# A change to a kernel

A Trainium2 kernel in raw Bass. Each change is traced through the code before it is run; then its result is given, and at the end why.

## The inputs

From the reference program:

~~~python
D_MODEL = 1024
BATCH = 1
SEQ = 512
DEPTH = 1
GRID_W = 64
CTX_LEN = 256
FF_HALF = 2816
F_GROUPS = 4
F_GROUP_DIM = 128
F_WIDTH = F_GROUPS * F_GROUP_DIM
M_HEADS = 4
M_HEAD_DIM = 256
M_WIDTH = M_HEADS * M_HEAD_DIM
CONV_K = 3
CHUNK = 128
N_ADA = 9
EPS = 1e-6
COL_F = 0
COL_Q = COL_F + F_WIDTH
COL_K = COL_Q + M_WIDTH
COL_V = COL_K + M_WIDTH
COL_O = COL_V + M_WIDTH
COL_GATES = COL_O + M_WIDTH
COL_BR = COL_GATES + 4 * M_HEADS
IN_WIDTH = COL_BR + 2 * D_MODEL
DN_HEADS = 8
DN_HEAD_DIM = 128
DN_DIM = DN_HEADS * DN_HEAD_DIM
DN_CHUNK = 64
CONV_WIDTH = 4
SGU_GROUPS = 8
SGU_GROUP_DIM = 128
SGU_DIM = SGU_GROUPS * SGU_GROUP_DIM
SGU_CHUNK = 128
N_GROUPS = 4
EXPERTS_PER_GROUP = 4
N_EXPERTS = N_GROUPS * EXPERTS_PER_GROUP
TOP_K_IN_GROUP = 2
EXPERT_FF = 256
DEEPNORM_ALPHA = (2.0 * DEPTH) ** 0.25
DEEPNORM_BETA = (8.0 * DEPTH) ** -0.25
LN_EPS = 1e-5
NORM_EPS = 1e-6
PROJ_SIZES = (3 * DN_DIM, DN_DIM, DN_HEADS, DN_HEADS, 2 * SGU_DIM, D_MODEL, D_MODEL)
def setup_inputs(seed=0):
    out = dict(first_inputs(seed))
    for name, value in second_inputs(seed + 1).items():
        if name != "x":
            out[name + "_2"] = value
    return out
def setup_inputs(seed=0):
    import zlib
    import numpy as np
    out = dict(_drawn_inputs(seed))
    spreads = {}
    factors = {'conv_b': 36.957,
     'head_g': 2.782,
     'sgu_ln_g_2': 5.486,
     'sgu_ln_b_2': 30.532,
     'router_group_b_2': 6.702,
     'router_expert_b_2': 29.398,
     'ln2_b_2': 2.851,
     'dn_norm_g_2': 2.803,
     'spatial_b_2': 2.76}
    for name, (base, spread) in spreads.items():
        noise = np.random.default_rng([zlib.crc32(name.encode()), seed]).standard_normal(out[name].shape)
        drawn = base * np.exp(spread * noise) if base else spread * noise
        out[name] = __import__('jax').numpy.asarray(drawn.astype(out[name].dtype))
    for name, factor in factors.items():
        out[name] = (out[name] * factor).astype(out[name].dtype)
    return out
~~~

## The kernel

This version passes the check below. Parts that the changes do not touch are left out, as marked.

~~~python
import contextlib
import numpy as np
import concourse.bass as bass
from concourse import mybir
F32 = mybir.dt.float32
F32R = mybir.dt.float32r
ALU = mybir.AluOpType
ACT = mybir.ActivationFunctionType
ds = bass.ds
P = 128
D = 1024
KT = D // P
T = 512
TC = 256
W = T + TC
# ... lines 16 to 19 left out
DH = 256
# ... lines 21 to 32 left out
RING_RAW, RING_W = 6, 6
ALPHA = 2.0 ** 0.25
# ... lines 35 to 40 left out
TMP = CONST + 4608
MAIN = TMP + 5 * W * 4 + 1024
# ... lines 43 to 47 left out
PARAM_AT = {}
_at = 0
for _n, _s in PARAM_SIZES:
    PARAM_AT[_n] = _at
# ... lines 52 to 59 left out
START = {}
# ... lines 61 to 67 left out
class Stage:
    def __init__(self, e, name):
        self.e, self.nc, self.name, self.used = e, e.nc, name, []
    def sem(self, name):
        s = self.nc.alloc_semaphore(f"{self.name}_{name}")
        self.used.append(s)
        return s
    def sb(self, name, shape, offset, dt=F32):
        size = int(np.prod(shape[1:])) * 4
        assert offset + size <= LIMIT, (self.name, name, offset + size - LIMIT)
        return self.nc.alloc_sbuf_tensor_at(f"{self.name}_{name}", shape, dt, offset=offset)
# ... lines 79 to 154 left out
def pe_feature_major(e, p, kt, ntile, xh, xl, ctx, between=None, ready=None, half=None):
    done = None
    order = [(n, k) for k in range(kt) for n in range(ntile)] if ready is not None else \
# ... lines 158 to 175 left out
def pe_token_major(e, p, ncol, xh, xl, ctx):
    done = None
    for t in range(NCH + (NCC if ctx else 0)):
        bank = e.bank[2 * p + t // 2] if t < NCH else e.bank[4 + p]
        out = bank[:, (t % 2) * ncol:(t % 2 + 1) * ncol]
        for k in range(KT):
            col = slice(k * ncol, (k + 1) * ncol)
            tok = slice(t * P, (t + 1) * P)
# ... lines 184 to 187 left out
def parts_of(w):
    return [(slice(0, T), 0)] + ([(slice(T, W), 1)] if w == W else [])
NSTRIP = 4
SLOT = 2 * P
EARLY = 9
PER_STEP = 3
class Conditioning:
    def __init__(self, e):
        self.e, self.st = e, Stage(e, "cond")
        self.SC = self.st.sb("sc", [P, KT, 32], MAIN + 141312)
        self.PS = self.st.sb("ps", [P, 2], MAIN + 142336)
        self.ring = [self.st.sb(f"ring{r}", [P, KT * SLOT], MAIN + r * 8192) for r in range(PER_STEP)]
        self.part = [self.st.sb(f"part{r}", [P, SLOT], TMP + 4 * W * 4 + r * SLOT * 4) for r in range(4)]
        self.landed = [self.st.sem(f"landed{r}") for r in range(PER_STEP)]
        self.used, self.parted, self.turned, self.mixed, self.chain = (
            self.st.sem(n) for n in ("used", "parted", "turned", "mixed", "chain"))
        self.steps = (ADA * D // SLOT - EARLY) // PER_STEP
        assert EARLY + PER_STEP * self.steps == ADA * D // SLOT
    def product(self, out, w):
        for k in range(KT):
            q = 32 * (k % NSTRIP)
            last = self.e.nc.tensor.matmul(out[q:q + 32, :], self.SC[:, k, :], w[:, k * SLOT:(k + 1) * SLOT],
                                           start=k < NSTRIP, stop=k >= KT - NSTRIP)
        return last
    def turn(self, out, part):
        for t in range(2):
            last = self.e.nc.tensor.matmul(out[:, 2 * t:2 * t + 2], part[:, t * P:(t + 1) * P], self.PS[:, :],
                                           start=True, stop=True)
        return last
    def shift(self, n0, n, src):
        at = PARAM_AT["b_ada"] + 2 * n0
        return self.e.nc.vector.tensor_tensor(
            self.e.mods[:, 2 * n0:2 * (n0 + n), :], src.rearrange("p (m s) -> p m s", s=2),
            self.e.params[:, at:at + 2 * n].unsqueeze(2).to_broadcast([P, 2 * n, 2]), ALU.add)
    def gains(self, before, after):
        e, V = self.e, self.e.nc.vector
        for s in range(2):
            for j in before:
                at, g = (3 * j + 1) * KT, PARAM_AT["norm_g"] + 2 * j * KT
                last = V.scalar_tensor_tensor(e.gs[:, j, :, s], e.mods[:, at:at + KT, s], 1.0, e.params[:, g:g + KT],
                                              ALU.add, ALU.mult)
            for j in after:
                at, g = (3 * j + 2) * KT, PARAM_AT["norm_g"] + (2 * j + 1) * KT
# ... lines 231 to 236 stand in the diff
        for r in range(PER_STEP):
            if i > 1:
                sp.wait_ge(self.used, PER_STEP * (i - 2) + r + 1)
            sp.dma_start(self.ring[r][:, :], self.e.dram["w_ada"][EARLY + PER_STEP * (i - 1) + r]
                         ).then_inc(self.landed[r], 16)
    def pe(self, pe, i):
        if i > 1:
            pe.wait_ge(self.parted, PER_STEP * (i - 1))
            for r in range(PER_STEP):
                n = PER_STEP * (i - 2) + r
                last = self.turn(self.e.bank[7][:, SLOT + 4 * r:SLOT + 4 * r + 4], self.part[n % 4])
            last.then_inc(self.turned, 1)
        if i <= self.steps:
            for r in range(PER_STEP):
                pe.wait_ge(self.landed[r], 16 * i)
                if i > 1 and r == PER_STEP - 1:
                    pe.wait_ge(self.mixed, i - 1)
                self.product(self.out(r), self.ring[r]).then_inc(self.used, 1)
    def act(self, act, i):
        if i <= self.steps:
            for r in range(PER_STEP):
                n = PER_STEP * (i - 1) + r
                act.wait_ge(self.used, PER_STEP * i)
                if n >= 4:
                    act.wait_ge(self.turned, (n - 4) // PER_STEP + 1)
                self.e.nc.scalar.activation(self.part[n % 4][:, :], self.out(r), ACT.Copy).then_inc(self.parted, 1)
    def dve(self, dve, i):
        if i > 1:
            dve.wait_ge(self.turned, i - 1)
            self.shift(EARLY + PER_STEP * (i - 2), PER_STEP, self.e.bank[7][:, SLOT:SLOT + 4 * PER_STEP]
                       ).then_inc(self.mixed, 1)
        if i > self.steps:
            dve.wait_ge(self.mixed, self.steps)
            self.gains((1, 2), (0, 1, 2)).then_inc(self.chain, 1)
class FirstNorm:
    def __init__(self, e, uh, ul):
        self.e, self.uh, self.ul = e, uh, ul
        e.cond = Conditioning(e)
        self.st = st = Stage(e, "n1")
        self.ada = [st.sb(f"ada{r}", [P, KT * SLOT], MAIN + 24576 + r * 8192) for r in range(EARLY)]
        self.part = [st.sb(f"part{r}", [P, SLOT], MAIN + 98304 + r * SLOT * 4) for r in range(EARLY)]
        self.x = st.sb("x", [P, KT, W], MAIN)
        self.sq = [st.sb(f"sq{r}", [P, W], TMP + r * W * 4) for r in range(2)]
        self.acc, self.rstd = st.sb("acc", [P, W], TMP + 2 * W * 4), st.sb("rstd", [P, W], TMP + 4 * W * 4)
        self.t = [st.sb(f"t{r}", [P, W], TMP + r * W * 4) for r in range(4)]
        self.landed = [st.sem(f"landed{r}") for r in range(EARLY)]
        self.x_in = [st.sem(f"x_in{h}") for h in range(2)]
        (self.params_in, self.used, self.parted, self.turned, self.silu, self.consts_set, self.chain, self.squared,
         self.summed, self.mean_ready, self.std_ready, self.rstd_ready, self.scaled, self.gains_set, self.normed,
# ... lines 286 to 291 stand in the diff
        e = self.e
        sp.dma_start(e.params[:, :], e.dram["params"]).then_inc(self.params_in, 16)
        sp.dma_start(e.ident[:, :], e.dram["ident"]).then_inc(self.params_in, 16)
        sp.dma_start(e.cond.PS[:, :], e.dram["strip_sel"]).then_inc(self.params_in, 16)
# ... lines 296 to 334 stand in the diff
            nc.scalar.activation(e.whi[p][:, :], e.raw[p][:, :], ACT.Copy).then_inc(e.w_hi, 1)
        act.wait_ge(self.params_in, 48)
        act.wait_ge(self.consts_set, 1)
        for s, n in enumerate(("c", "c_ctx")):
            at = PARAM_AT[n]
            nc.scalar.activation(e.cond.SC[:, :, s], e.params[:, at:at + KT], ACT.Silu).then_inc(self.silu, 1)
        for k in range(KT):
            act.wait_ge(self.x_in[2 * k // KT], 16)
            if k >= 2:
                act.wait_ge(self.summed, k - 1)
            nc.scalar.activation(self.sq[k % 2][:, :], self.x[:, k, :], ACT.Square).then_inc(self.squared, 1)
        act.wait_ge(self.mean_ready, 1)
        for c, s in parts_of(W):
# ... lines 348 to 358 stand in the diff
            for c, s in parts_of(W):
                last = nc.scalar.activation(self.t[k % 4][:, c], self.x[:, k, c], ACT.Identity,
                                            scale=e.gs[:, 0, k, s:s + 1], bias=e.mods[:, k, s:s + 1])
# ... lines 362 to 368 stand in the diff
        nc, e = self.e.nc, self.e
        V = nc.vector
        def low(p):
            dve.wait_ge(e.w_hi, p + 1)
            V.tensor_tensor(e.wlo[p][:, :], e.raw[p][:, :], e.whi[p][:, :].bitcast(F32), ALU.subtract
                            ).then_inc(e.w_split, 1)
        V.memset(e.one_col[:, :], 1.0)
# ... lines 376 to 378 left out
        V.memset(e.cond.SC[:, :, :], 0.0)
# ... lines 380 to 382 left out
            if k == 0:
                V.tensor_copy(self.acc[:, :], self.sq[0][:, :]).then_inc(self.summed, 1)
            else:
                dve.wait_ge(self.summed, k)
                V.tensor_tensor(self.acc[:, :], self.acc[:, :], self.sq[k % 2][:, :], ALU.add).then_inc(self.summed, 1)
# ... lines 388 to 408 stand in the diff
        self.e, self.squares = e, squares
        if squares:
            self.sq = [st.sb(f"run_sq{r}", [P, w], TMP + r * W * 4) for r in range(2)]
            self.squared = st.sem("run_squared")
        self.acc = st.sb("run_acc", [P, w], TMP + 4 * W * 4)
        self.summed = st.sem("run_summed")
# ... lines 415 to 428 left out
class NormFront:
    def __init__(self, e, name, w, y, uh, ul, seg, acc=None, post=None, pre=None, rstd=None, store=None):
        self.e, self.st, self.w, self.y, self.uh, self.ul = e, Stage(e, name), w, y, uh, ul
        self.acc, self.post, self.pre, self.store, self.rstd = acc, post, pre, store, rstd
        self.after = e.summed if e.block is not None else None
# ... lines 434 to 436 left out
        self.mean_ready, self.std_ready, self.rstd_ready, self.scaled, self.added, self.squared, self.sq_summed, \
            self.normed, self.hi_ready, self.lo_ready, self.kept, self.stored = (self.st.sem(n) for n in (
                "mean_ready", "std_ready", "rstd_ready", "scaled", "added", "squared", "sq_summed", "normed",
                "hi_ready", "lo_ready", "kept", "stored"))
    def r(self, n, s):
        if self.rstd is not None:
            return self.rstd[:, slice(T, W) if s else slice(0, T)]
        bank = self.e.bank[(4, 6)[n] + s]
# ... lines 445 to 457 left out
    def pe(self, pe):
# ... lines 459 to 466 left out
        if self.pre is not None:
            pe.wait_ge(self.std_ready, 1)
# ... lines 469 to 474 left out
    def act(self, act):
        nc, e = self.e.nc, self.e
        def root(n):
            for c, s in parts_of(self.w):
                last = nc.scalar.activation(self.r(n, s), self.r(n, s), ACT.Sqrt, bias=e.eps[:, 0:1])
            last.then_inc(self.std_ready, 1)
# ... lines 481 to 502 left out
    def dve(self, dve):
        nc, e, y = self.e.nc, self.e, self.y
        def scale(k, gain, j, done, n):
            for c, s in parts_of(self.w):
                last = nc.vector.scalar_tensor_tensor(self.t(k, s, n), y[:, k, c], gain[:, j, k, s:s + 1], self.r(n, s),
                                                      ALU.mult, ALU.mult)
            last.then_inc(done, 1)
        def invert(n):
            dve.wait_ge(self.std_ready, n + 1)
# ... lines 512 to 515 left out
        if self.post is not None:
# ... lines 517 to 521 left out
            for k in range(KT):
# ... lines 523 to 528 left out
                dve.wait_ge(self.scaled, k + 1)
# ... lines 530 to 558 left out
def ffn(e, name, up, down, w, htiles, uh, ul, y, hid_at, front=None, late_load=None, cond=None):
    st = Stage(e, name)
# ... lines 561 to 565 left out
    silu_ready, hi_ready, lo_ready, loaded = (st.sem(n) for n in ("silu_ready", "hi_ready", "lo_ready", "loaded"))
# ... lines 567 to 572 left out
    with block_of(e) as block:
        @block.sync
        def _(sp):
            if front is not None:
                front.sp(sp)
            fed = sp_span[0]
            if cond is not None:
                for i in range(1, cond.steps + 1):
                    feed_sp(e, sp, (fed, fed + 1))
                    if i == 1:
                        sp.wait_ge(front.normed, KT)
                    fed += 1
                    cond.sp(sp, i)
# ... lines 586 to 595 left out
        def _(pe):
            if front is not None:
                front.pe(pe)
            for half in range(2):
                def up_slot(nm, i, p, g, ih, gh, ready=None):
                    pe_slot_begin(e, pe, g)
                    pe_feature_major(e, p, KT, 2, uh, ul, ctx, ready=ready).then_inc(e.slot_done, 1)
                g0, g1 = START[f"{up}{half}"]
                if front is not None and half == 0:
                    slots(pe, g0, g0 + 1, lambda *s: up_slot(*s, ready=lambda k: pe.wait_ge(front.lo_ready, k + 1)))
                    if cond is not None:
                        for g in range(g0 + 1, g1):
                            slots(pe, g, g + 1, up_slot)
                            if g - g0 <= cond.steps + 1:
                                cond.pe(pe, g - g0)
                    else:
                        slots(pe, g0 + 1, g1, up_slot)
                else:
                    slots(pe, g0, g1, up_slot)
                def down_slot(nm, i, p, g, ih, gh, ready=None):
                    pe_slot_begin(e, pe, g)
                    pe_feature_major(e, p, htiles, 1, hh, hl, ctx, ready=ready).then_inc(e.slot_done, 1)
# ... lines 618 to 621 left out
        def _(act):
            if front is not None:
                front.act(act)
            for half in range(2):
# ... lines 626 to 635 left out
                g0, g1 = START[f"{up}{half}"]
                if cond is not None and half == 0:
                    for g in range(g0, g1):
                        slots(act, g, g + 1, silu_slot)
                        if 1 <= g - g0 <= cond.steps + 1:
                            cond.act(act, g - g0)
                else:
                    slots(act, g0, g1, silu_slot)
            slots(act, *START[f"{down}1"], lambda nm, i, p, g, ih, gh: running.act(act, tile_at(y, i), i, p, g))
        @block.vector
        def _(dve):
            if front is not None:
                front.dve(dve)
                dve.wait_ge(e.slot_done, a + 1)
            if cond is None:
                running.dve_start(dve)
            for half in range(2):
# ... lines 653 to 658 left out
                                                       ALU.mult)
                    last.then_inc(e.acc_free, 1)
                    dve.wait_ge(hi_ready, n + 1)
                    nc.vector.tensor_tensor(tile_at(hl, i), v[p][:, :], tile_at(hh, i).bitcast(F32), ALU.subtract
                                            ).then_inc(lo_ready, 1)
                g0, g1 = START[f"{up}{half}"]
                if cond is not None and half == 0:
                    for g in range(g0, g1):
                        if 1 <= g - g0 <= cond.steps + 1:
                            cond.dve(dve, g - g0)
                        slots(dve, g, g + 1, mul_slot)
                    running.dve_start(dve)
                else:
                    slots(dve, g0, g1, mul_slot)
                def out_slot(nm, i, p, g, ih, gh):
                    dve.wait_ge(e.slot_done, g + 1)
# ... lines 675 to 687 left out
    if front is not None:
        front.st.close()
    if cond is not None:
        cond.st.close()
# ... lines 692 to 753 left out
        for st in r.stages:
            st.close()
def project_1(e, uh, ul, K, Q, V, XF, bias_tok, front, rows):
    st = Stage(e, "proj")
# ... lines 758 to 760 left out
    bias_in, tap_done, silu_done, spilled = (st.sem(n) for n in ("bias_in", "tap_done", "silu_done", "spilled"))
# ... lines 762 to 768 left out
    with block_of(e) as block:
        @block.sync
        def _(sp):
            front.sp(sp)
            sp.wait_ge(front.lo_ready, KT)
# ... lines 774 to 782 left out
        def _(pe):
# ... lines 784 to 794 left out
            slots(pe, *START["gates"], fm(1, True, ready=lambda k: pe.wait_ge(front.lo_ready, k + 1)))
# ... lines 796 to 803 left out
        def _(act):
            g0 = START["gates"][0]
            at = PARAM_AT["bgate"]
            front.act(act)
            act.wait_ge(e.slot_done, g0 + 1)
            act.wait_ge(front.stored, 16)
            nc.scalar.activation(GR[:, 0:T], e.bank[2 * (g0 % 2)][:, :], ACT.Identity, bias=e.params[:, at:at + 1])
            nc.scalar.activation(GR[:, T:W], e.bank[4 + g0 % 2][:, 0:TC], ACT.Identity,
                                 bias=e.params[:, at:at + 1]).then_inc(e.acc_free, 1)
# ... lines 813 to 899 left out
class Fourier:
    def __init__(self, e, XF, yh, yl, at, c_at, uh, ul):
        self.e, self.st, self.XF, self.yh, self.yl, self.uh, self.ul = e, Stage(e, "four"), XF, yh, yl, uh, ul
        sb = self.st.sb
# ... lines 904 to 906 left out
        self.const_in, self.ab_psum, self.ab_ready, self.y_psum, self.y_part, self.hi_ready, self.lo_ready, self.u_in = (
            self.st.sem(n) for n in ("const_in", "ab_psum", "ab_ready", "y_psum", "y_part", "hi_ready", "lo_ready",
                                     "u_in"))
        self.dft_in = [self.st.sem(f"dft_in{s}") for s in range(2)]
# ... lines 911 to 972 left out
class ScanRows:
    def __init__(self, e, GR, LF, B, RM, ZERO, MP, GC, AE):
        self.e, self.st = e, Stage(e, "rows")
        self.GR, self.LF, self.B, self.RM, self.ZERO, self.MP, self.GC, self.AE = GR, LF, B, RM, ZERO, MP, GC, AE
        self.pre_ready, self.abs_ready, self.exp_ready, self.ln_ready, self.rows_ready, self.col_psum, self.col_ready, \
            self.chain = (self.st.sem(n) for n in ("pre_ready", "abs_ready", "exp_ready", "ln_ready", "rows_ready",
# ... lines 979 to 983 left out
    def act_gates(self, act):
# ... lines 985 to 988 left out
        nc.scalar.activation(self.RM[:, :], self.B[:, :], ACT.Exp, scale=-1.0).then_inc(self.exp_ready, 1)
# ... lines 990 to 1035 left out
        for m, (rows, bank, at) in enumerate(((self.LF, 6, 0), (self.B, 6, n * R), (self.GR, 7, 0))):
# ... lines 1037 to 1048 left out
def scan(e, Q, K, V, C, S, HT, RM, LF, GC, AE, DEC, SEL, MASK, tnum_at, four):
    st = Stage(e, "scan")
# ... lines 1051 to 1065 left out
    RD = [st.sb(f"rd{r}", [P, 2, MH], tnum_at + 2 * 4128 + r * 32) for r in range(2)]
    sel_in, zeroed, dec_psum, dec_ready, turned, kept, bc_done, w1_done, wm_done, sw_done, kw_done, num_done, inter_done, aged, upd_done,         c_done, t_done, rd_done, h_first, h_scaled, h_again, chain = (
            st.sem(n) for n in ("sel_in", "zeroed", "dec_psum", "dec_ready", "turned", "kept", "bc_done", "w1_done",
# ... lines 1069 to 1081 left out
    with block_of(e) as block:
# ... lines 1083 to 1094 left out
        def _(pe):
            def turn(n):
                kind, c, m = turns[n]
                cc, out = slice(c * P, (c + 1) * P), e.bank[2 + n % 4]
                if n >= 4:
                    pe.wait_ge(kept, n - 3)
                for t in range(4):
                    if kind == "k":
                        last = nc.tensor.transpose(out[:, t * P:(t + 1) * P], K[:, 4 * m + t, cc], e.ident[:, :])
                    else:
                        for k in range(2):
                            last = nc.tensor.matmul(out[:, t * P:(t + 1) * P], K[:, 2 * t + k, cc], Q[:, 2 * t + k, cc],
                                                    start=k == 0, stop=k == 1)
                last.then_inc(turned, 1)
# ... lines 1109 to 1166 left out
        def _(act):
            def keep(n):
                kind, c, m = turns[n]
                act.wait_ge(turned, n + 1)
                out = S[:, c, :, :] if kind == "s" else K[:, 4 * m:4 * m + 4, c * P:(c + 1) * P]
                nc.scalar.activation(out, e.bank[2 + n % 4][:, :].rearrange("p (m c) -> p m c", c=P), ACT.Copy,
                                     scale=DH ** -0.5).then_inc(kept, 1)
            def weigh(g):
# ... lines 1175 to 1180 left out
                nc.scalar.activation(WM[:, :, :], W1[:, :, :], ACT.Exp, scale=-1.0).then_inc(wm_done, 1)
                if upd[g]:
# ... lines 1183 to 1186 left out
                    for h in range(MH):
                        last = nc.scalar.activation(KW[g % 2][:, h, :].rearrange("p (t c) -> p t c", c=P),
                                                    K[:, 2 * h:2 * h + 2, c:c + P], ACT.Copy,
                                                    scale=WM[:, h, end:end + 1])
# ... lines 1191 to 1202 left out
            def settle(g):
# ... lines 1204 to 1206 left out
                for h in range(MH):
                    last = nc.scalar.activation(HT[:, ch, h * DH:(h + 1) * DH], TN[r][:, h, 0:DH], ACT.Copy,
                                                scale=RD[r][:, 1, h:h + 1])
# ... lines 1210 to 1246 left out
        def _(dve):
# ... lines 1248 to 1252 left out
            def shift(g):
                j, d, c, ch, end = where(g)
                dve.wait_ge(bc_done, g + 1)
                if g:
                    dve.wait_ge(wm_done, g)
                for h in range(MH):
                    at = ch * R + 32 * d + h
                    last = nc.vector.scalar_tensor_tensor(W1[:, h, :], e.bank[g % 2][:, h * P:(h + 1) * P],
                                                          GC[:, at:at + 1], MASK[:, d * P:(d + 1) * P],
                                                          ALU.subtract, ALU.add)
                last.then_inc(w1_done, 1)
# ... lines 1264 to 1320 left out
class TurnGate:
    def __init__(self, e, name, x, heads, rstd, gain, gate, oh, ol, factor=None):
        self.e, self.st, self.heads, self.wide, self.factor = e, Stage(e, name), heads, D // heads, factor
        self.x, self.rstd, self.gain, self.gate, self.oh, self.ol = x, rstd, gain, gate, oh, ol
# ... lines 1325 to 1328 left out
        self.chain, self.ms_ready, self.sd_ready, self.scaled, self.turned, self.v_ready, self.hi_ready, self.lo_ready = (
            self.st.sem(n) for n in ("chain", "ms_ready", "sd_ready", "scaled", "turned", "v_ready", "hi_ready",
                                     "lo_ready"))
    def dve_norm(self, dve):
# ... lines 1333 to 1361 left out
        last.then_inc(self.scaled, 1)
# ... lines 1363 to 1368 left out
    def pe(self, pe, i):
        e = self.e
        pe.wait_ge(self.scaled, 1)
        if i:
            pe.wait_ge(self.v_ready, 2 * i)
        for n in range(2):
# ... lines 1375 to 1377 left out
            last.then_inc(self.turned, 1)
# ... lines 1379 to 1382 left out
    def dve(self, dve, i):
# ... lines 1384 to 1386 left out
        for n in range(2):
            dve.wait_ge(self.turned, 2 * i + n + 1)
# ... lines 1389 to 1400 left out
        return pe_feature_major(e, p, KT, 2, xh, xl, False, between=norm and (lambda: norm.pe(pe, i)), ready=ready)
# ... lines 1402 to 1429 left out
def product_gate_split(e, seg, xh, xl, gate, other, yh, yl, ready=None, pe_last=None, act_last=None):
    st = Stage(e, seg + "_s")
    nc = e.nc
    t_ready, v_ready, hi_ready = (st.sem(n) for n in ("t_ready", "v_ready", "hi_ready"))
# ... lines 1434 to 1460 left out
        return pe_feature_major(e, p, KT, 2, xh, xl, False, ready=ready)
# ... lines 1462 to 1464 left out
def product_out(e, seg, xh, xl, out, res, res_src, res_after, squares, ready):
    st = Stage(e, seg)
    res_in = st.sem("res_in")
# ... lines 1468 to 1495 left out
class DeltaRows:
    def __init__(self, e, GR, R, SEL, COL, GL, at):
        self.e, self.st, self.GR, self.R, self.SEL, self.COL, self.GL = e, Stage(e, "drows"), GR, R, SEL, COL, GL
# ... lines 1499 to 1501 left out
        self.sel_in, self.x_ready, self.abs_ready, self.exp_ready, self.ln_ready, self.beta_ready, self.g_ready, \
            self.kd_pre, self.rows_ready, self.col_psum, self.col_ready, self.gl_ready, self.chain = (
                self.st.sem(n) for n in ("sel_in", "x_ready", "abs_ready", "exp_ready", "ln_ready", "beta_ready",
# ... lines 1505 to 1508 left out
    def act_rows(self, act):
# ... lines 1510 to 1517 left out
        nc.scalar.activation(t2[:, :], t1[:, :], ACT.Exp, scale=-1.0).then_inc(self.exp_ready, 1)
# ... lines 1519 to 1570 left out
def project_delta(e, xh, xl, QF, KF, KT_, VT, GR, RQ, CN, CK, front, rows, at, R, SEL, COL, GL, LMASK, DMASK, areas, reload):
    st = Stage(e, "proj2")
# ... lines 1573 to 1577 left out
    con_done, tap_done, silu_done, spilled, turned, kept, squared, r2_done, rr_done, chain = (
        st.sem(n) for n in ("con_done", "tap_done", "silu_done", "spilled", "turned", "kept", "squared", "r2_done",
                            "rr_done", "chain"))
    a, b = START["gates2"][0], START["wqkv2"][1]
    g0, g1 = START["wqkv2"]
# ... lines 1583 to 1601 left out
    LM0, PB, KD, KBE, S, X1, XT1, QK1, QK2, N1, WT, VN = (
        halves(n, units) for n in ("lm0", "pb", "kd", "kbe", "s", "x1", "xt1", "qk1", "qk2", "n1", "wt", "vn"))
# ... lines 1604 to 1607 left out
    s = {n: sd.sem(n) for n in names}
# ... lines 1609 to 1628 left out
    half_done = st.sem("half_done")
    with block_of(e) as block:
        @block.sync
        def _(sp):
            feed_sp(e, sp, (sp_span[0], sp_span[0] + 1))
            front.sp(sp)
            sp.wait_ge(front.lo_ready, KT)
# ... lines 1636 to 1645 left out
            wait(sp, "scaled", ALL)
            reload(sp)
        @block.gpsimd
        def _(pool):
# ... lines 1650 to 1662 left out
            def scale(c, x):
                wait(pool, "o_psum", 2 * (c - 1) + x + 1)
                wait(pool, "v_psum", 2 * (c - 1) + x + 1)
                hh = slice(4 * x, 4 * x + 4)
                kt, vt = KT_[:, c, hh, :], VT[:, c, hh, :]
                for out, src, col in ((four(KD[x]), kt, COL[:, c, 3, hh]), (four(KBE[x]), kt, CK[:, c, hh]),
                                      (vt, vt, COL[:, c, 1, hh])):
                    last = nc.gpsimd.tensor_tensor(out, src, col.unsqueeze(2).to_broadcast([P, 4, P]), ALU.mult)
                last.then_inc(s["scaled"], 1)
# ... lines 1672 to 1694 left out
        def _(pe):
# ... lines 1696 to 1702 left out
            def turn_slot(i):
                for n in range(2):
                    if n == 0:
                        pe.wait_ge(silu_done, i + 1)
                    else:
                        pe.wait_ge(e.acc_free, g0 + i + 1)
# ... lines 1709 to 1716 left out
                    last.then_inc(turned, 1)
            slots(pe, *START["gates2"], fm(1, ready=lambda k: pe.wait_ge(front.lo_ready, k + 1)))
# ... lines 1719 to 1781 left out
            def turn(c, m, x):
                wait(pe, "p_ready", step(c, m + 1, x) + 1)
                for n in range(4):
                    last = nc.tensor.transpose(head(e.bank[x], n), head(XT[c % 2][x], n), e.ident[:, :])
                last.then_inc(s["t_psum"], 1)
# ... lines 1787 to 1795 left out
            def keys(c, x):
                wait(pe, "xt_ready", step(c, LAST, x) + 1)
                wait(pe, "scaled", 2 * c + x + 1)
# ... lines 1799 to 1878 left out
        def _(act):
# ... lines 1880 to 1882 left out
            def begin(i):
                p = (g0 + i) % 2
                if i:
                    act.wait_ge(e.acc_free, g0 + i)
                for n in range(2):
                    if i == NS - 1 and n == 0:
                        act.wait_ge(half_done, 1)
                    else:
                        act.wait_ge(e.slot_done, g0 + i + 1)
                    nc.scalar.activation(con[n][:, :], e.bank[2 * p + n][:, :], ACT.Copy,
                                         scale=column_of(e, conv_w + 72, i, n)).then_inc(con_done, 1)
            def finish(i):
                for n in range(2):
                    act.wait_ge(tap_done, 6 * i + 3 * n + 3)
                    if i > NQK:
                        act.wait_ge(turned, 2 * i - 1 + n)
                    nc.scalar.activation(target(i, n), con[n][:, :], ACT.Silu
                                         ).then_inc(e.acc_free if n else silu_done, 1)
            def square(i):
                for n in range(2):
                    act.wait_ge(turned, 2 * i + n + 1)
# ... lines 1904 to 1911 left out
            def decay(c, x):
                wait(act, "dec", 2 * c + x + 1)
                nc.scalar.activation(EA[:, :], EA[:, :], ACT.Exp)
                nc.scalar.activation(EB[:, :], EB[:, :], ACT.Exp, scale=-1.0).then_inc(s["dec_exp"], 1)
# ... lines 1916 to 1924 left out
            def turn(c, m, x):
                wait(act, "t_psum", tstep(c, m, x) + 1)
                wait(act, "xy_psum", step(c, m, x) + 1)
                nc.scalar.activation(X[c % 2][x][:, :], e.bank[x][:, :], ACT.Copy).then_inc(s["x_ready"], 1)
# ... lines 1929 to 1936 left out
            def inter(c, x):
                wait(act, "i_psum", 2 * c + x + 1)
                wait(act, "scaled", 2 * c + x + 1)
                for n in range(4):
                    h = 4 * x + n
                    last = nc.scalar.activation(VT[:, c, h, :], head(out_banks[x][0], n), ACT.Copy,
                                                scale=COL[:, c, 2, h:h + 1])
# ... lines 1944 to 1986 left out
        def _(dve):
# ... lines 1988 to 2003 left out
            def keep(i):
                for n in range(2):
                    m = 2 * i + n - DNH
                    dve.wait_ge(turned, 2 * i + n + 1)
# ... lines 2008 to 2114 left out
def sgu_project(e, xh, xl, VT, LNP, UG, space):
    st = Stage(e, "sguv")
# ... lines 2117 to 2121 left out
    ln_in, gelu_done, var_ready, std_ready, chain = (st.sem(n) for n in ("ln_in", "gelu_done", "var_ready", "std_ready",
# ... lines 2123 to 2126 left out
    with block_of(e) as block:
# ... lines 2128 to 2148 left out
        def _(act):
# ... lines 2150 to 2159 left out
            nc.scalar.activation(rs[:, :], mv[:, :, 1], ACT.Sqrt, bias=e.eps[:, 1:2]).then_inc(std_ready, 1)
# ... lines 2161 to 2167 left out
        def _(dve):
# ... lines 2169 to 2182 left out
            dve.wait_ge(std_ready, 1)
# ... lines 2184 to 2192 left out
class Spatial:
    def __init__(self, e, VT, UG, WS, SB, gh, gl):
        self.e, self.st = e, Stage(e, "spat")
# ... lines 2196 to 2200 left out
        self.ws_in, self.w_ready, self.mixed, self.t_ready, self.v_ready, self.hi_ready, self.lo_ready = (
            self.st.sem(n) for n in ("ws_in", "w_ready", "mixed", "t_ready", "v_ready", "hi_ready", "lo_ready"))
# ... lines 2203 to 2250 left out
class OutRows:
    def __init__(self, e, yh, yl, X, XR, LN1, at):
        self.e, self.st, self.yh, self.yl, self.ready = e, Stage(e, "late"), yh, yl, None
        self.X, self.XR, self.LN1 = X, XR, LN1
        self.a, self.b = START["w_out2"]
        sb = self.st.sb
# ... lines 2257 to 2264 left out
        self.flat_ready, self.logits_turned = self.st.sem("flat_ready"), self.st.sem("logits_turned")
        self.res_in, self.rw_in, self.ln_in, self.res_turned, self.res_rows, self.rwh_ready, self.rwl_ready, \
            self.gw_ready, self.const_psum, self.turned, self.hi_ready, self.lo_ready, self.routed, self.mv_ready, \
            self.sd_ready, self.chain, self.half_row, self.row_ready = (self.st.sem(n) for n in (
# ... lines 2269 to 2292 left out
    def act_residual(self, act, n):
        t, half = n // 2, n % 2
        act.wait_ge(self.res_turned, n + 1)
        self.e.nc.scalar.activation(self.X[:, t, half * 512:(half + 1) * 512], self.e.bank[4 + n % 4][:, :], ACT.Copy,
                                    scale=ALPHA).then_inc(self.res_rows, 1)
# ... lines 2298 to 2303 left out
    def pe(self, pe):
        nc, e = self.e.nc, self.e
        def product(p, t, k):
            out = e.bank[2 * p + t // 2][:, (t % 2) * 256:(t % 2 + 1) * 256]
            col, tok = slice(k * 256, (k + 1) * 256), slice(t * P, (t + 1) * P)
            nc.tensor.matmul(out, self.yh[:, k, tok], e.whi[p][:, col], start=k == 0, stop=False)
            nc.tensor.matmul(out, self.yh[:, k, tok], e.wlo[p][:, col], start=False, stop=False)
            return nc.tensor.matmul(out, self.yl[:, k, tok], e.whi[p][:, col], start=False, stop=k == KT - 1)
        def turn(i):
            pe.wait_ge(e.acc_free, self.a + i + 1)
            if i:
                pe.wait_ge(self.lo_ready, 2 * i)
            else:
                pe.wait_ge(self.res_rows, 2 * NCH)
            for n in range(2):
                for t in range(NCH):
                    last = nc.tensor.transpose(e.bank[4 + n][:, t * P:(t + 1) * P],
                                               self.X[:, t, (2 * i + n) * P:(2 * i + n + 1) * P], e.ident[:, :])
                last.then_inc(self.turned, 1)
# ... lines 2323 to 2369 left out
    def act(self, act):
# ... lines 2371 to 2375 left out
        for i in range(self.b - self.a):
            if i:
                act.wait_ge(self.routed, i)
            for n in range(2):
                act.wait_ge(self.turned, 2 * i + n + 1)
# ... lines 2381 to 2456 left out
class Grouping:
    def __init__(self, e, late, tok, dest, gsel):
        self.e, self.st, self.late = e, Stage(e, "route"), late
# ... lines 2460 to 2477 left out
        self.const_in, self.e1_pre, self.e1_ready, self.e2_pre, self.e2_ready, self.mg_ready, self.count_psum, \
            self.dest_ready, self.rec_ready, self.gsel_ready, self.chain = (
                self.st.sem(n) for n in ("const_in", "e1_pre", "e1_ready", "e2_pre", "e2_ready", "mg_ready", "count_psum",
# ... lines 2481 to 2517 left out
        V = nc.vector
# ... lines 2519 to 2587 left out
        V, done = self.e.nc.vector, [0]
# ... lines 2589 to 2598 left out
def moe(e, lead, late):
    nc = e.nc
    st = Stage(e, "moe")
# ... lines 2602 to 2623 left out
    landed = [st.sem(f"landed{r}") for r in range(RING_RAW)]
# ... lines 2625 to 2632 left out
    order = []
# ... lines 2634 to 2909 left out
def layout_stream(w, kt, ntile, order=None):
# ... lines 2911 to 2931 left out
def layout_inputs(i):
# ... lines 2933 to 2940 left out
    order = (0, 2, 1, 3)
    dram["gates"] = layout_stream(pad_rows([gt[:, 4 * m:4 * m + 4] for m in order]), KT, 1)
    params = {
# ... lines 2944 to 3041 left out
    e.params, e.mods = resident("params", [P, NPARAM]), resident("mods", [P, ADA * KT, 2])
    e.gs, e.gg = resident("gs", [P, 3, KT, 2]), resident("gg", [P, 3, KT, 2])
    e.ident, e.ones, e.mean_ones = (resident(n, [P, P]) for n in ("ident", "ones", "mean_ones"))
    e.one_col, e.eps = resident("one_col", [P, 1]), resident("eps", [P, 2])
    e.bank = [nc.alloc_psum_tensor(f"bank{b}", [P, 512], F32) for b in range(8)]
# ... lines 3047 to 3050 left out
def program(nc, dram):
# ... lines 3052 to 3054 left out
    n1 = FirstNorm(e, uh, ul)
    y = nc.alloc_sbuf_tensor_at("y_a", [P, KT, W], F32, offset=MAIN)
    xr = nc.alloc_sbuf_tensor_at("xr", [P, KT, W], F32, offset=MAIN + 24576)
    with one_block(e):
        acc = ffn(e, "fa", "gu_a", "dn_a", W, HTILES, uh, ul, y, MAIN + 73728, front=n1, late_load=(xr, dram["x"]),
                  cond=e.cond)
# ... lines 3061 to 3063 left out
        K, V, Q = at("K", [P, KT, W], 74752), at("V", [P, NCH + NCC, D + MH], 99328), at("Q", [P, KT, T], 124032)
# ... lines 3065 to 3073 left out
    S, HT = at("S", [P, NCH, MH, P], 41216), at("HT", [P, NCH, D], 58368)
# ... lines 3075 to 3097 left out
    with one_block(e):
# ... lines 3099 to 3106 left out
        COL, GL = at("COL", [P, NCH, 4, DNH], 125952), at("GL", [P, DNH, NCH], 126464)
# ... lines 3108 to 3163 left out
~~~

## The check

Each version is built for the chip and then run in the instruction-level simulator with its race detector on. The run must end, and the outputs must be finite and agree with the reference within bounds. A version can fail by a data race, a semaphore race, a deadlock, NaN or inf, wrong values, a read of memory that it has not written, or a refusal by the build. The simulator fills memory that was never written with NaN and refuses most reads of bytes that still belong to an earlier tile. The race detector takes semaphore waits and drains, with what follows from them, as order. Queue order serves between TensorE's matmuls and transposes, except in the row-tile case below; on another engine it does not order a compute instruction's write after an earlier compute instruction's read, whatever the distance. It also counts as data races, when nothing orders them, two engines on one PSUM bank and 32-partition quadrant, reads included; two matmuls from different row tiles of one tiling mode into one bank and quadrant; and two Pool instructions in which different Q7 cores both read or both write the same 16 partitions, the cores being counted from each operand's start partition. A wait on an engine's compute instruction covers its earlier compute instructions. Most reads of SBUF or PSUM bytes last written under another tensor's name are refused, padding included.

## Change 1, to the kernel above

~~~diff
--- before.py
+++ after.py
@@ -231,6 +231,13 @@
                 last = V.scalar_tensor_tensor(e.gg[:, j, :, s], e.mods[:, at:at + KT, s], 1.0 if j == 1 else 0.5,
                                               e.params[:, g:g + KT], ALU.mult, ALU.mult)
         return last
+    def first_gains(self, j):
+        e, k = self.e, slice(2 * j, 2 * j + 2)
+        for s in range(2):
+            g = PARAM_AT["norm_g"] + 2 * j
+            last = e.nc.vector.scalar_tensor_tensor(e.gs[:, 0, k, s], e.mods[:, KT + 2 * j:KT + 2 * j + 2, s], 1.0,
+                                                    e.params[:, g:g + 2], ALU.add, ALU.mult)
+        return last
     def out(self, r):
         return self.e.bank[6 + r // 2][:, (r % 2) * SLOT:(r % 2 + 1) * SLOT]
     def sp(self, sp, i):
@@ -286,6 +293,7 @@
          self.hi_ready, self.lo_ready) = (st.sem(n) for n in (
              "params_in", "used", "parted", "turned", "silu", "consts_set", "chain", "squared", "summed", "mean_ready",
              "std_ready", "rstd_ready", "scaled", "gains_set", "normed", "hi_ready", "lo_ready"))
+        self.order = [r for j in range(KT // 2) for r in (j, KT // 2 + j)] + [KT]
         self.out = [e.bank[r // 2][:, (r % 2) * SLOT:(r % 2 + 1) * SLOT] for r in range(EARLY)]
         assert EARLY * SLOT == (2 * KT + 2) * P
     def sp(self, sp):
@@ -296,39 +304,40 @@
         for h in range(2):
             kk = slice(h * KT // 2, (h + 1) * KT // 2)
             sp.dma_start(self.x[:, kk, :], e.dram["x"][:, kk, :]).then_inc(self.x_in[h], 16)
-        for r in range(EARLY):
-            if r == EARLY - 1:
+        for n, r in enumerate(self.order):
+            if n == 4:
                 sp.dma_start(e.raw[0][:, :], e.dram["gu_a0"][0]).then_inc(e.w_landed[0], 16)
             sp.dma_start(self.ada[r][:, :], e.dram["w_ada"][r]).then_inc(self.landed[r], 16)
         sp.dma_start(e.raw[1][:, :], e.dram["gu_a0"][1]).then_inc(e.w_landed[1], 16)
     def pe(self, pe):
         nc, e = self.e.nc, self.e
-        def turn(out, r0, r1):
-            pe.wait_ge(self.parted, r1)
-            for r in range(r0, r1):
-                last = e.cond.turn(out[:, 4 * (r - r0):4 * (r - r0) + 4], self.part[r])
-            return last
+        def turn(n0, n1, bank):
+            pe.wait_ge(self.parted, n1)
+            for n in range(n0, n1):
+                r = self.order[n]
+                last = e.cond.turn(bank[:, 4 * r:4 * r + 4], self.part[r])
+            last.then_inc(self.turned, 1)
         pe.wait_ge(self.silu, 2)
         pe.wait_ge(self.params_in, 48)
-        for r in range(EARLY):
+        for n, r in enumerate(self.order):
             pe.wait_ge(self.landed[r], 16)
             e.cond.product(self.out[r], self.ada[r]).then_inc(self.used, 1)
-            if r == 0:
+            if n == 0:
                 pe.wait_ge(self.summed, KT)
                 for c, s in parts_of(W):
                     last = nc.tensor.matmul(e.bank[6 + s][:, 0:c.stop - c.start], e.mean_ones[:, :], self.acc[:, c],
                                             start=True, stop=True)
                 last.then_inc(self.mean_ready, 1)
-            if r in (3, 5, 7):
-                turn(e.bank[5][:, 4 * (r - 3):4 * (r - 1)], r - 3, r - 1)
-            if r == 7:
-                turn(e.bank[5][:, 24:32], 6, 8).then_inc(self.turned, 1)
-        turn(e.bank[7][:, 0:4], 8, 9).then_inc(self.turned, 1)
+            if n in (3, 5, 7):
+                turn(n - 3, n - 1, e.bank[5])
+            if n == 7:
+                turn(6, 8, e.bank[5])
+        turn(8, 9, e.bank[7])
     def act(self, act):
         nc, e = self.e.nc, self.e
-        def parts(r0, r1):
-            act.wait_ge(self.used, r1)
-            for r in range(r0, r1):
+        def parts(n0, n1):
+            act.wait_ge(self.used, n1)
+            for r in self.order[n0:n1]:
                 nc.scalar.activation(self.part[r][:, :], self.out[r], ACT.Copy).then_inc(self.parted, 1)
         def high(p):
             act.wait_ge(e.w_landed[p], 16)
@@ -348,11 +357,14 @@
             last = nc.scalar.activation(self.acc[:, c], e.bank[6 + s][:, 0:c.stop - c.start], ACT.Sqrt,
                                         bias=e.eps[:, 0:1])
         last.then_inc(self.std_ready, 1)
-        for r in range(0, 8, 2):
-            parts(r, r + 2)
+        parts(0, 2)
         high(0)
-        act.wait_ge(self.gains_set, 1)
+        parts(2, 4)
         for k in range(KT):
+            if k in (2, 4):
+                parts(2 + k, 4 + k)
+            if k % 2 == 0:
+                act.wait_ge(self.gains_set, k // 2 + 1)
             act.wait_ge(self.scaled, k + 1)
             if k >= 4:
                 act.wait_ge(self.lo_ready, k - 3)
@@ -362,7 +374,7 @@
             last.then_inc(self.normed, 1)
             act.wait_ge(self.normed, k + 1)
             nc.scalar.activation(self.uh[:, k, :], self.t[k % 4][:, :], ACT.Copy).then_inc(self.hi_ready, 1)
-            if k == 0:
+            if k == 5:
                 parts(8, 9)
         high(1)
     def dve(self, dve):
@@ -388,21 +400,31 @@
         dve.wait_ge(self.std_ready, 1)
         V.reciprocal(self.rstd[:, :], self.acc[:, :]).then_inc(self.rstd_ready, 1)
         dve.wait_ge(self.rstd_ready, 1)
+        def scale(k):
+            V.tensor_tensor(self.x[:, k, :], self.x[:, k, :], self.rstd[:, :], ALU.mult).then_inc(self.scaled, 1)
+        def first_mods(j):
+            dve.wait_ge(self.turned, j + 1)
+            for r in (j, KT // 2 + j):
+                last = e.cond.shift(r, 1, e.bank[5][:, 4 * r:4 * r + 4])
+            last.then_inc(self.chain, 1)
+            dve.wait_ge(self.chain, j + 1)
+            e.cond.first_gains(j).then_inc(self.gains_set, 1)
+        scale(0)
+        first_mods(0)
+        scale(1)
+        low(0)
+        scale(2)
         for k in range(KT):
-            V.tensor_tensor(self.x[:, k, :], self.x[:, k, :], self.rstd[:, :], ALU.mult).then_inc(self.scaled, 1)
-        dve.wait_ge(self.turned, 1)
-        e.cond.shift(0, 8, e.bank[5][:, 0:32]).then_inc(self.chain, 1)
-        dve.wait_ge(self.chain, 1)
-        e.cond.gains((0,), ()).then_inc(self.gains_set, 1)
-        low(0)
-        for k in range(KT):
+            if k + 3 < KT:
+                scale(k + 3)
+            if k % 2 == 0 and k < 6:
+                first_mods(k // 2 + 1)
             dve.wait_ge(self.hi_ready, k + 1)
             V.tensor_tensor(self.ul[:, k, :], self.t[k % 4][:, :], self.uh[:, k, :].bitcast(F32), ALU.subtract
                             ).then_inc(self.lo_ready, 1)
-            if k == 2:
-                dve.wait_ge(self.turned, 2)
-                e.cond.shift(8, 1, e.bank[7][:, 0:4]).then_inc(self.chain, 1)
-                dve.wait_ge(self.chain, 2)
+        dve.wait_ge(self.turned, 5)
+        e.cond.shift(8, 1, e.bank[7][:, 32:36]).then_inc(self.chain, 1)
+        dve.wait_ge(self.chain, 5)
         low(1)
 class RunningSum:
     def __init__(self, e, st, w, squares):
~~~

### Trace

1. The diff, hunk by hunk.
 - Hunk 1 adds `first_gains(j)`. It writes `gs[:, 0, 2j:2j+2, s]` from `mods[:, 8+2j:10+2j, s]` and `params`.
 - Hunk 2 adds `self.order`. With KT=8 it is [0,4,1,5,2,6,3,7,8]. `self.out[r]` is unchanged: bank r//2, half r%2.
 - Hunk 3, SP: `w_ada` loads go in that order, and `raw[0]` is issued at n=4.
 - Hunk 3, PE: products go in the new order. `turn(n0,n1,bank)` writes columns 4r..4r+4 of bank 5 (bank 7 for r=8) and increments `turned` on every call.
 - Hunk 3, ACT: `parts(n0,n1)` waits for `used` >= n1, then reads `out[r]` for r in `order[n0:n1]`.
 - Hunk 4, ACT: the parts calls are spread out, as (0,2), high(0), (2,4), then (4,6) at k=2, (6,8) at k=4 and (8,9) at k=5. `gains_set` is waited at 1 to 4.
 - Hunk 5, DVE: `scale(k)`, `first_mods(j)` and the low parts are interleaved. `turned` is waited at 1 to 5, and `chain` counts to 5.

2. Indices and values. `shift(r,1,...)` writes mods 2r and 2r+1. For j=0, r=0 gives mods 0,1 and r=4 gives mods 8,9, which are the scale entries `first_gains(0)` reads at KT+0. For j=3, r=3 gives 6,7 and r=7 gives 14,15, and `first_gains(3)` reads 14,15. The source columns are 4r..4r+4 of bank 5 in `turn` and in `first_mods` alike. For r=8 both sides use bank 7 columns 32..36. In `shift`, `src.rearrange("p (m s) -> p m s", s=2)` has four columns and gives two m by two s, against 2n=2. The values agree.

3. Same-engine read after write in `first_mods`: does `first_gains` see new mods? `last.then_inc(self.chain, 1)` sits on the second shift, and `dve.wait_ge(self.chain, j + 1)` covers that instruction and the earlier shift. This is ordered.

4. Can the waits lock up?
 - PE n=0 needs `summed` 8, which DVE supplies before its `std_ready` wait. ACT parts(0,2) needs `used` 2, reached after n=1. PE n=3 then needs `parted` 2, giving `turned` 1, and DVE gives `gains_set` 1 and `scaled` 1.
 - DVE `low(0)` needs `w_hi` 1 from high(0), which ACT runs without waiting for gains.
 - At k=0, DVE issues scale(3) and waits for `turned` 2. That needs `parted` 4 from parts(2,4), before ACT's loop.
 - At k=2, DVE waits for `turned` 3, which needs `parted` 6. ACT gives this at its own k=2, before its `gains_set` 2 wait, and that count was already set at DVE k=0.
 - At k=4, `turned` 4 needs parts(6,8), which ACT issues before its `lo_ready` 1 wait.
 - The last, `turned` 5, needs parts(8,9) at ACT k=5, where `gains_set` 3 and `lo_ready` 2 are already available.
 No cycle appears.

5. PSUM in the first trips: which banks do PE and ACT touch together? The products are:
 - n=0, r=0: bank 0 columns 0..256.
 - n=1, r=4: bank 2 columns 0..256.
 - n=2, r=1: bank 0 columns 256..512.
 - n=3, r=5: bank 2 columns 256..512.
 ACT's parts(0,2) waits `act.wait_ge(self.used, n1)` with n1=2, then reads `out[0]` in bank 0 and `out[4]` in bank 2. All 128 partitions are read, and the products write all four 32-partition strips.

6. Does something hold PE back at n=2 until ACT has read bank 0? PE's lines there are `pe.wait_ge(self.landed[r], 16)`, with r=1, and then the product. `landed[1]` comes from a DMA that SP issues with no wait on `parted`. The mean block runs only at n=0 and waits for `summed`, which precedes ACT's parts. The first PE wait on `parted` is in `turn(n - 3, n - 1, e.bank[5])` at n=3, after the products for n=2 and n=3 are issued. In the other direction, ACT waits only for `used` 2, so its read is not ordered after `used` 3. The read of bank 0 and the write of bank 0 therefore have no edge either way. The columns are disjoint, but the Trainium skill's PSUM page says a different address in one bank and quadrant still collides, and asks for guarding by bank and quadrant. The earlier order avoided this: parts(0,2) read r=0 and 1, both halves of bank 0, after `used` 2, and PE had moved on to bank 1.

7. The same shape in the middle and at the end. parts(2,4) waits for `used` 4 and reads r=1 (bank 0) and r=5 (bank 2). PE at n=4 and n=5 writes r=2 (bank 1) and r=6 (bank 3), so nothing clashes. parts(4,6) waits for `used` 6 and reads banks 1 and 3, while n=6 (r=3, bank 1) and n=7 (r=7, bank 3) may be running. PE's wait before them is `parted` 4 at n=5, which does not cover these reads. That is a second unordered pair of the same kind. parts(6,8) is ordered, since PE waits for `parted` 8 in turn(6,8) at n=7, and the one product that follows, r=8, is in bank 4.

8. Bank 5 between PE and DVE. `first_mods(0)` waits for `turned` 1 and reads bank 5 columns 0..4 and 16..20. PE at n=5 runs turn(2,4) into bank 5 after `parted` 4, and ACT reaches that through parts(0,2), high(0) and parts(2,4). None of these waits for `chain` or `gains_set`. DVE's read and PE's next write in bank 5 are unordered too. Previously a single `turned` increment followed every write to bank 5. At n=7, turn(6,8) needs ACT's k=4, whose `parts` comes after `gains_set` 2 only, so turn(6,8) is not ordered after the read in `first_mods(2)` either.

9. Bank 7, columns 32..36. turn(8,9) follows `parted` 9, which ACT gives after its Sqrt reads of banks 6 and 7 in the mean step. DVE reads it after `turned` 5. This one is ordered.

10. Weighing. Semaphore counts, indices and operand rules hold, and no deadlock shows. Three places leave two engines on one PSUM bank and quadrant unordered. The first met is ACT's parts(0,2) on bank 0 against PE's product for r=1. The missing order does not depend on the schedule, so the race detector should report it. The forecast is a data race from a PSUM bank conflict.

Verdict before the run: it fails with a data race (chance of passing: 3 in 100).

### Result

The version failed with a data race.

~~~text
PsumBankConflict: PSUM bank conflict (core 0): Activation READ(bank0) and the earlier PE WRITE(bank0) both use PSUM bank 0, partitions 0-31, and nothing orders them: the earlier instruction is PE instruction #23 and engine Activation is only synchronized with PE instructions through #18.
Prior Instruction I-486 :  PE Matmult out=[dt.float32@bank0_set+256:[[512, 32], [1, 256]]] in=[dt.float32@n1_ada1_76_set+1024:[[2048, 128], [1, 256]], dt.float32@cond_sc_66_set+128:[[256, 128], [1, 32]]] start_tensor_calc=False stop_tensor_calc=True tile_size=(128, 32) tile_position=(0, 0) 
Current Instruction I-2908 : ACT Activation wait:S[n1_used]>=2 out=[dt.float32@n1_part0_84_set:[[256, 128], [1, 256]]] in=[dt.float32@bank0_set:[[512, 128], [1, 256]], 0, 1, 0] func=ActivationFunctionType.Copy  update:S[n1_parted]++1
~~~

## Trying a fix

Step 6 found it: the Activation read waits `n1_used` >= 2, while the PE write at `bank0_set+256` is the third product, r=1. Steps 7 and 8 name its siblings. Pairs in `self.order` need whole banks, and turned columns need banks nobody still reads.

~~~diff
--- before.py
+++ after.py
@@ -295,5 +295,5 @@
              "std_ready", "rstd_ready", "scaled", "gains_set", "normed", "hi_ready", "lo_ready"))
         self.order = [r for j in range(KT // 2) for r in (j, KT // 2 + j)] + [KT]
-        self.out = [e.bank[r // 2][:, (r % 2) * SLOT:(r % 2 + 1) * SLOT] for r in range(EARLY)]
+        self.out = [e.bank[n // 2][:, (n % 2) * SLOT:(n % 2 + 1) * SLOT] for n in map(self.order.index, range(EARLY))]
         assert EARLY * SLOT == (2 * KT + 2) * P
     def sp(self, sp):
@@ -330,7 +330,7 @@
                 last.then_inc(self.mean_ready, 1)
             if n in (3, 5, 7):
-                turn(n - 3, n - 1, e.bank[5])
+                turn(n - 3, n - 1, e.bank[(n - 3) // 2])
             if n == 7:
-                turn(6, 8, e.bank[5])
+                turn(6, 8, e.bank[3])
         turn(8, 9, e.bank[7])
     def act(self, act):
@@ -406,5 +406,5 @@
             dve.wait_ge(self.turned, j + 1)
             for r in (j, KT // 2 + j):
-                last = e.cond.shift(r, 1, e.bank[5][:, 4 * r:4 * r + 4])
+                last = e.cond.shift(r, 1, e.bank[j][:, 4 * r:4 * r + 4])
             last.then_inc(self.chain, 1)
             dve.wait_ge(self.chain, j + 1)
~~~

Each pair now fills one bank before ACT reads it, and its `parted` wait precedes the turn back into that bank. Each `first_mods(j)` reads its own bank. The new risk is slot 0 reusing banks 0 and 1, but its `lo_ready` 1 wait follows `first_mods(0)` and `first_mods(1)`; banks 2 and 3 likely wait for slot 1. No wait or count changes, so a pass is likely, short of a hidden second fault. Chance of passing: 88 in 100.

The patched version failed with a data race.

~~~text
RaceCondition: Single-core race (core 0)
WRITE(ul_a_65) without proper synchronization with prior op READ(n1_ada3_78) which is PE instruction #59, but this WRITE is only synchronized with PE instructions through #58.
Prior Instruction I-528 :  PE Matmult wait:S[n1_landed3]>=16 out=[dt.float32@bank3_set:[[512, 32], [1, 256]]] in=[dt.float32@n1_ada3_78_set:[[2048, 128], [1, 256]], dt.float32@cond_sc_66_set:[[256, 128], [1, 32]]] start_tensor_calc=True stop_tensor_calc=False tile_size=(128, 32) tile_position=(0, 0) 
Current Instruction I-3247 : DVE TensorTensor wait:S[n1_hi_ready]>=1 out=[dt.float32r@ul_a_65_set:[[6144, 128], [1, 768]]] in=[dt.float32@n1_t0_98_set:[[768, 128], [1, 768]], dt.float32@uh_a_64_set:[[6144, 128], [1, 768]]] op=AluOpType.subtract  update:S[n1_lo_ready]++1
~~~

### A second try, on top of the first

The PSUM conflict is gone, and a fault that it hid shows. DVE's first write of `ul_a`, at k=0, shares bytes with `n1_ada3`, which PE instruction #59 reads for r=3. In `self.order` r=3 is n=6, but `turned` 2, inside `first_mods(1)`, follows only the products through n=5. `hi_ready` 1 adds nothing later. The old order used r=3 fourth. The likely layout puts `uh` over the first three `ada` areas and `ul` over the next three, so the line defining `self.order` broke the match between area and time of use. Areas must be handed out by n in both SP and PE. Then areas 0 to 2 are finished at `used` 4 and areas 3 to 5 at `turned` 2, with no added wait.

~~~diff
--- before.py
+++ after.py
@@ -308,5 +308,5 @@
             if n == 4:
                 sp.dma_start(e.raw[0][:, :], e.dram["gu_a0"][0]).then_inc(e.w_landed[0], 16)
-            sp.dma_start(self.ada[r][:, :], e.dram["w_ada"][r]).then_inc(self.landed[r], 16)
+            sp.dma_start(self.ada[n][:, :], e.dram["w_ada"][r]).then_inc(self.landed[r], 16)
         sp.dma_start(e.raw[1][:, :], e.dram["gu_a0"][1]).then_inc(e.w_landed[1], 16)
     def pe(self, pe):
@@ -322,5 +322,5 @@
         for n, r in enumerate(self.order):
             pe.wait_ge(self.landed[r], 16)
-            e.cond.product(self.out[r], self.ada[r]).then_inc(self.used, 1)
+            e.cond.product(self.out[r], self.ada[n]).then_inc(self.used, 1)
             if n == 0:
                 pe.wait_ge(self.summed, KT)
~~~

ACT first writes `uh` after `used` 4 and DVE first writes `ul` after `turned` 2, so the areas likely beneath them have been read for good. Load and product still name one area and one `landed[r]`, so values, space and counts stay the same, and no wait is added that could lock up. What remains is the unprinted placement of `uh_a` and `ul_a`, or a further overlap hidden so far. Chance of passing: 88 in 100.

The patched version passed the check.

The run confirms that handing out `ada` areas by n, with bank pairs by n, leaves no fault that the check finds; the patched version was not run on a chip. The patch cures both faults, adds no wait and gives up no part of the change. No single hunk was tested alone. The placement of `uh` and `ul` was a guess at left-out lines: the second message shows only that `ul_a` shares bytes with `n1_ada3`, and nothing shown places `uh`.

## Why change 1 failed

The first fault is the one in steps 6 to 8. The rule is in the check and on the Trainium skill's PSUM page: two engines need an order per bank and quadrant, not per column. Before the change, each pair of `parts` covered one whole bank that PE had left, and DVE waited for the last turn into bank 5.

The second fault is a write after a read across engines in SBUF. For compute instructions on two engines, areas that share bytes need the later write to be ordered after the earlier read, by waits or drains and what follows from them. Before the change DVE waited for `turned` 1, which came after the products for r=0 to 7, before it wrote any of `ul`. The finer `turned` counts removed that cover, and the new order moved the product for r=3 to n=6, after the turn that `turned` 2 marks.

For the first fault, the PSUM page says that two engines on one bank and quadrant at once raise `PSUM_COLLISION` on trn2, and that colliding reads mostly get wrong data. So on a chip the results can be wrong when the accesses overlap in time, though this kernel was not run on one.

The trace in hindsight. The forecast was right, and step 6 decided it. Step 1 miscounts the hunks: the diff has six, the move of `parts(8, 9)` to k=5 is the fifth, and the DVE change is the sixth. No run tests steps 7 and 8 apart from step 6, but the printed code supports both, and the patched version mends both places. The trace compared PSUM banks but never asked which SBUF areas are reused once `turned` counts in stages, so it missed the fault that the first one hid. The patched version keeps the waits that step 4 traced, and it ran to the end, which supports that step's finding of no deadlock.

To carry over. When a change reorders matmuls whose outputs share PSUM banks in pairs, recompute which bank each pair of reads covers and check that the next product goes to another bank or waits for the read, since disjoint columns of one bank and quadrant do not protect it. Do the same for input areas whose bytes a later tensor reuses: when one late wait is split into stages, an early stage may not cover the read of the bytes that are written after it.
